# A change to a kernel

A Trainium2 kernel in raw Bass. Each change is traced through the code before it is run; then its result is given, and at the end why.

## The inputs

From the reference program:

~~~python
D_MODEL = 1024
BATCH = 1
SEQ = 512
DEPTH = 2
CHUNK = 64
HEAD_DIM = 64
N_HEADS = (D_MODEL // 2) // HEAD_DIM
N_KV_HEADS = N_HEADS // 4
Q_PER_KV = N_HEADS // N_KV_HEADS
ATTN_WIDTH = N_HEADS * HEAD_DIM
KV_WIDTH = N_KV_HEADS * HEAD_DIM
WINDOW = 128
WINDOW_CHUNKS = WINDOW // CHUNK
POOL_WINDOWS = (2, 4, 8, 16)
POOL_GROUPS = len(POOL_WINDOWS)
POOL_WIDTH = D_MODEL // 2
POOL_GROUP_DIM = POOL_WIDTH // POOL_GROUPS
D_FF = ((8 * D_MODEL // 3 + 255) // 256) * 256
IN_WIDTH = ATTN_WIDTH + 2 * KV_WIDTH + POOL_WIDTH + 2 * D_MODEL
ROPE_THETA = 10000.0
EPS = 1e-6
N_ADA = 9
kernel_name = "hybrid_swa_sink_pool_macaron_adaln"
_drawn_inputs = setup_inputs
def setup_inputs(seed: int = 0) -> dict:
    key = jax.random.key(seed)
    ks = jax.random.split(key, 20)
    f32 = jnp.float32
    def nrm(k, shape, scale):
        return jax.random.normal(k, shape, f32) * scale
    x = nrm(ks[0], (BATCH, SEQ, D_MODEL), 1.0)
    c = nrm(ks[1], (BATCH, D_MODEL), 1.0)
    start = jax.random.randint(ks[2], (BATCH, 1), 0, 64, dtype=jnp.int32) * CHUNK
    positions = start + jnp.arange(SEQ, dtype=jnp.int32)[None, :]
    return {
        "x": x,
        "c": c,
        "positions": positions,
        "w_ada": nrm(ks[3], (DEPTH, D_MODEL, N_ADA * D_MODEL), 0.5 * D_MODEL ** -0.5),
        "b_ada": nrm(ks[4], (DEPTH, N_ADA * D_MODEL), 0.02),
        "norm_g": 1.0 + nrm(ks[5], (DEPTH, 3, D_MODEL), 0.05),
        "w_ff1_up": nrm(ks[6], (DEPTH, D_MODEL, 2 * D_FF), D_MODEL ** -0.5),
        "w_ff1_down": nrm(ks[7], (DEPTH, D_FF, D_MODEL), D_FF ** -0.5),
        "w_in": nrm(ks[8], (DEPTH, D_MODEL, IN_WIDTH), D_MODEL ** -0.5),
        "q_norm_g": 1.0 + nrm(ks[9], (DEPTH, HEAD_DIM), 0.05),
        "k_norm_g": 1.0 + nrm(ks[10], (DEPTH, HEAD_DIM), 0.05),
        "sinks": nrm(ks[11], (DEPTH, N_HEADS), 0.5),
        "w_pool_grp": nrm(ks[12], (DEPTH, POOL_GROUPS, POOL_GROUP_DIM, POOL_GROUP_DIM), POOL_GROUP_DIM ** -0.5),
        "pool_scale": 1.0 + nrm(ks[13], (DEPTH, POOL_WIDTH), 0.1),
        "w_attn_o": nrm(ks[14], (DEPTH, ATTN_WIDTH, D_MODEL), ATTN_WIDTH ** -0.5),
        "w_pool_o": nrm(ks[15], (DEPTH, POOL_WIDTH, D_MODEL), POOL_WIDTH ** -0.5),
        "w_out": nrm(ks[16], (DEPTH, D_MODEL, D_MODEL), D_MODEL ** -0.5),
        "w_ff2_up": nrm(ks[17], (DEPTH, D_MODEL, 2 * D_FF), D_MODEL ** -0.5),
        "w_ff2_down": nrm(ks[18], (DEPTH, D_FF, D_MODEL), D_FF ** -0.5),
    }
def setup_inputs(seed=0):
    import zlib
    import numpy as np
    out = dict(_drawn_inputs(seed))
    spreads = {}
    factors = {'norm_g': 2.914, 'q_norm_g': 8.0, 'k_norm_g': 8.0, 'sinks': 8.0}
    for name, (base, spread) in spreads.items():
        noise = np.random.default_rng([zlib.crc32(name.encode()), seed]).standard_normal(out[name].shape)
        drawn = base * np.exp(spread * noise) if base else spread * noise
        out[name] = __import__('jax').numpy.asarray(drawn.astype(out[name].dtype))
    for name, factor in factors.items():
        out[name] = (out[name] * factor).astype(out[name].dtype)
    return out
~~~

## The kernel

This version passes the check below. Parts that the changes do not touch are left out, as marked.

~~~python
from contextlib import ExitStack
import numpy as np
import concourse.bass as bass
from concourse import mybir
F32 = mybir.dt.float32
F32R = mybir.dt.float32r
I32 = mybir.dt.int32
ALU = mybir.AluOpType
ACT = mybir.ActivationFunctionType
AX_X = mybir.AxisListType.X
P = 128
D = 1024
S = 512
DEPTH = 2
CHUNK = 64
N_CHUNKS = S // CHUNK
HEAD = 64
N_HEADS = 8
N_KV = 2
# ... lines 20 to 22 left out
D_FF = 2816
N_ADA = 9
EPS = 1e-6
ROPE_THETA = 10000.0
KT = D // P
JT = S // P
HALF_FT = D_FF // P // 2
ATTN_W = N_HEADS * HEAD
KV_W = N_KV * HEAD
POOL_W = D // 2
# ... lines 33 to 35 left out
STAGE_SLOTS, BANKS = 3, 5
STAGE_W = HALF_FT * 2 * P
HI_W = HALF_FT * P
AHEAD = 3
BLOCKS = 4
BLOCK_W = D // BLOCKS
# ... lines 42 to 45 left out
FF_TILES = 2 * HALF_FT + KT
# ... lines 47 to 50 left out
T_Y = T_GP + KT
T_OUT = T_Y + 2 * KT
MIX_TILES = T_OUT + KT
# ... lines 54 to 66 left out
FF_ADA = 3 * KT
ADA_PIECES = 3 * FF_ADA
FF_GROUPS = 3
ADA_GROUPS = 3 * FF_GROUPS
ADA_STEP = 3
SQ = 32
# ... lines 73 to 83 stand in the diff
ATT0 = T_P + 6
SOFT = 7 * N_CHUNKS
def soft_a(a):
    return 7 * a + 4
HALF = HEAD // 2
HEADS_W, HEADS_AT = 40, 8
K_ID, K_HEADS, K_FREQ, K_SIGN, K_CNT = 0, P, P + HEADS_W, P + HEADS_W + 1, P + HEADS_W + 2
# ... lines 91 to 97 left out
ROUND = 12582912.0
SIN_MAX = 3.1415925
# ... lines 100 to 112 left out
def trunk(nc, x, c, positions, w_ada, b_ada, norm_g, w_ff1_up, w_ff1_down, w_in, q_norm_g, k_norm_g,
          sinks, w_pool_grp, pool_scale, w_attn_o, w_pool_o, w_out, w_ff2_up, w_ff2_down, consts, out):
    ctx = ExitStack()
    with ctx:
        place = [nc.sbuf_base + (-nc.sbuf_base) % 64]
        def region(nbytes):
            at = place[0]
            place[0] += nbytes + (-nbytes) % 32
            return at
        def at(name, shape, dt, offset):
            return nc.alloc_sbuf_tensor_at(name, shape, dt, offset=offset)
        KB2 = S * 4
        r_stage = region(STAGE_SLOTS * STAGE_W * 4)
        r_hi = region(BANKS * HI_W * 4)
        r_x = region(KT * KB2)
        r_u = region(2 * KT * KB2)
        r_h = region(2 * HALF_FT * KB2)
        r_g = region(KT * KB2)
        r_e = region(4 * KB2)
        r_a = region(3 * (PAD + S) * 4)
        r_misc = region(7 * KB2)
# ... lines 134 to 139 left out
        x_rows = at("x_rows", [P, JT, D], F32, r_u)
        out_rows = at("out_rows", [P, JT, D], F32, r_u + KT * KB2)
        h_hi = at("h_hi", [P, HALF_FT, S], F32R, r_h)
        h_lo = at("h_lo", [P, HALF_FT, S], F32R, r_h + HALF_FT * KB2)
        LO = HALF_FT - KT
# ... lines 145 to 148 left out
        x_sq = [at(f"x_sq{i}", [P, D], F32, o) for i, o in enumerate((r_h + 5 * KT * BLOCK_W * 4, r_a))]
# ... lines 150 to 175 left out
        ada_stage = [at(f"ada_stage{i}", [P, D], F32, o) for i, o in enumerate((r_e, r_e + D * 4, r_a))]
        ada_acc = at("ada_acc", [P, D], F32, region(D * 4))
        ada_turned = at("ada_turned", [P, D // 2], F32, r_a + D * 4)
        ada_part = at("ada_part", [P, FF_GROUPS * ADA_SUMS], F32, region(FF_GROUPS * ADA_SUMS * 4))
        ada_quads = at("ada_quads", [SQ, 4, FF_GROUPS * ADA_SUMS], F32, region(4 * FF_GROUPS * ADA_SUMS * 4))
        block_rows = [at(f"block_rows{i}", [P, P], F32, r + 4 * KB2 + i * P * 4) for i in range(2)]
        consts_s = at("consts_s", [P, K_W], F32, region(K_W * 4))
        ones = at("ones", [P, 1], F32, region(32))
        rows = at("rows", [P, DEPTH, P], F32, r_g)
        c_rows = at("c_rows", [KT, P], F32, r_g + DEPTH * P * 4)
# ... lines 186 to 189 left out
        bias_t = at("bias_t", [P, START_TILES], F32, region(START_TILES * 4))
        x_ss = at("x_ss", [P, JT], F32, region(32))
        vec = at("vec", [P, DEPTH, N_ROWS], F32, region(DEPTH * N_ROWS * 4))
        lay = at("lay", [P, N_ROWS], F32, region(N_ROWS * 4))
        sink_all = at("sink_all", [P, DEPTH, 4], F32, region(DEPTH * 16))
        neg_sink = at("neg_sink", [P, 4], F32, region(32))
        c_act = at("c_act", [P, KT], F32, region(KT * 4))
        ada_sum = at("ada_sum", [P, N_ADA * KT], F32, region(N_ADA * KT * 4))
        shift_b = at("shift_b", [P, 3, 2, KT], F32, region(6 * KT * 4))
        gate_v = at("gate_v", [P, KT], F32, region(KT * 4))
        scale = at("scale", [P, 3, KT], F32, region(3 * KT * 4))
# ... lines 201 to 206 stand in the diff
        sink_d = at("sink_d", [P, 2, 4], F32, region(32))
        e_sum = at("e_sum", [P, 2, 4], F32, region(32))
        e_sink = at("e_sink", [P, 2, 4], F32, region(32))
        den = at("den", [P, 4], F32, region(32))
        inv_den = at("inv_den", [P, 4], F32, region(32))
        edge = at("edge", [P, PAD], F32, region(PAD * 4))
# ... lines 213 to 219 left out
        bank = [ctx.enter_context(nc.psum_tensor(f"bank{i}", [P, S], F32)) for i in range(BANKS)]
        ps5, ps6, ps7 = [ctx.enter_context(nc.psum_tensor(f"ps{i}", [P, S], F32)) for i in (5, 6, 7)]
        def out_bank(t):
            return (ps5, ps6, ps7, bank[2], bank[0], bank[1])[t % OUT_BANKS]
# ... lines 224 to 227 left out
        def sem(name):
            return ctx.enter_context(nc.semaphore(name))
# ... lines 230 to 248 left out
        silu_ready = sem("silu_ready")
        h_hi_ready = sem("h_hi_ready")
        h_lo_ready = sem("h_lo_ready")
        x_updated = sem("x_updated")
        squared = sem("squared")
# ... lines 254 to 259 stand in the diff
        u_lo_ready = sem("u_lo_ready")
        half_done = sem("half_done")
        gate_step = sem("gate_step")
        vec_step = sem("vec_step")
        ada_used = sem("ada_used")
        ada_summed = sem("ada_summed")
# ... lines 266 to 312 left out
        def tiles_before(l, i, half=0):
            return l * TILES + (0, 2 * FF_TILES, 2 * FF_TILES + MIX_TILES)[i] + half * FF_TILES
        def loads_before(l, i, half=0):
            per = (0, 2 * FF_LOADS, 2 * FF_LOADS + len(MIX_LOADS))
            return l * (LOADS // STAGE_SLOTS) + per[i] // STAGE_SLOTS + half * (FF_LOADS // STAGE_SLOTS)
        def x_before(l, i, half=0):
            return l * (2 * KT + 3 * HX) + (0, KT + HX, KT + 2 * HX)[i] + half * KT
        def event(l, i):
            return 3 * l + i
        def products_before(l, i, half):
            return l * 4 * HALF_FT + (0, 0, 2)[i] * HALF_FT + half * HALF_FT
        def pieces_before(l, i, half=0):
            return l * ADA_PIECES + (0, 2 * FF_ADA, 2 * FF_ADA)[i] + half * FF_ADA
        def turn_sets(l, i, half):
            if half:
                return [range(FF_GROUPS)] if i == 0 else []
            return [range(1), range(1, FF_GROUPS)] if i == 0 or l < DEPTH - 1 else [range(1)]
        def turns_before(l, i, half=0):
            return 5 * l + (0, 3, 3)[i] + 2 * half
        def ff_pieces(l, i, half):
            if i == 0:
                return FF_ADA
            return (FF_ADA if l < DEPTH - 1 else KT) * (1 - half)
        def groups_before(l, i, half=0):
# ... lines 337 to 343 stand in the diff
        def ff_load_of(n):
            return n // 2, n % 2
        MIX_LOAD_OF = {t + j: (i, j) for i, (t, k) in enumerate(MIX_LOADS) for j in range(k)}
        def depth(kind, n):
            if kind == "ff":
                return KT if n < 2 * HALF_FT or n >= FF_TILES else HALF_FT
            return QPK if T_Y <= n < T_OUT else KT
# ... lines 351 to 378 left out
        N_LATE = 16 * (2 * DEPTH + 1)
        block = ctx.enter_context(nc.Block())
        @block.sync
        def _(sp):
            def ff_half(l, i, half, up, down):
# ... lines 384 to 386 left out
                for n in range(FF_LOADS):
# ... lines 388 to 397 left out
                    elif n < HALF_FT:
                        up_load(up_v, l, half, n)
                    else:
                        m = 2 * (n - HALF_FT)
                        sp.dma_start(dst[:, :, :], down_v[l, :, half * HALF_FT:(half + 1) * HALF_FT, m * P:(m + 2) * P]
# ... lines 403 to 409 left out
            def up_load(up_v, l, half, n):
                s = n % STAGE_SLOTS
                dst = stage[s][:, :].rearrange("p (k c) -> p k c", c=2 * P)
                at = (half * HALF_FT + n) * P
# ... lines 414 to 416 left out
            def unit_load(u):
                src = w_ada.rearrange("l (k p) n -> l p k n", p=P)
                for i, (v, b) in enumerate(unit_blocks(u)):
                    sp.dma_start(ada_block[unit_at(u) + i][:, :, :],
                                 src[0, :, :, v * D + b * BLOCK_W:v * D + (b + 1) * BLOCK_W]).then_inc(unit_in[u], 16)
# ... lines 422 to 425 left out
            def ada_piece(l, i, half, a):
                g, k = divmod(a, KT)
# ... lines 428 to 434 left out
                sp.dma_start(ada_stage[a % ADA_SLOTS][:, :], src[l + (i > 0 and g > 0), k, :, v * D:(v + 1) * D]
                             ).then_inc(ada_in[a % ADA_SLOTS], 16)
            def mix(l):
# ... lines 438 to 441 left out
                for n, (t, k) in enumerate(MIX_LOADS):
# ... lines 443 to 446 left out
                    else:
                        last = sum(MIX_LOADS[n - STAGE_SLOTS]) - 1
# ... lines 449 to 457 left out
                    elif t == T_K:
# ... lines 459 to 465 left out
                    elif t < T_Y:
                        col = P_OFF + (t - T_P) * P
                        sp.dma_start(dst[:, :, 0:k * P], in_v[l, :, :, col:col + k * P]).then_inc(loaded[s], LOADED)
                    elif t < T_OUT:
# ... lines 470 to 475 left out
                    else:
                        sp.dma_start(dst[:, :, :], out_v[l, :, :, (t - T_OUT) * P:(t - T_OUT + 2) * P]
# ... lines 478 to 492 left out
            for l in range(DEPTH):
# ... lines 494 to 498 left out
            for t in range(2 * JT):
                h, j = divmod(t, JT)
                sp.wait_ge((turned_kept, turned_kept_act)[t % 2], t // 2 + 1)
                half = slice(h * D // 2, (h + 1) * D // 2)
# ... lines 503 to 505 left out
        def _(pool):
# ... lines 507 to 511 left out
            def window_sums(l, g):
# ... lines 513 to 516 left out
                for i in range(g + 1):
# ... lines 518 to 521 left out
                    nc.gpsimd.tensor_tensor(pool_s[i % 2][:, PAD:], src[:, PAD:], src[:, PAD - step:PAD + S - step],
                                            ALU.add).then_inc(pool_step, 1)
                    src = pool_s[i % 2]
            nc.gpsimd.memset(ones[:, :], 1.0).then_inc(pads_zeroed, 1)
# ... lines 526 to 529 left out
            for i in range(DEPTH):
# ... lines 531 to 533 left out
            for row, src in ((C_QG, q_norm_g), (C_KG, k_norm_g)):
                for i in range(DEPTH):
# ... lines 536 to 539 left out
            for l in range(DEPTH):
# ... lines 541 to 552 left out
                for half in range(2):
                    for n in range(FF_TILES - AHEAD * (l == DEPTH - 1 and half == 1)):
                        low_part("ff", tiles_before(l, 2, half), n + AHEAD)
        @block.scalar
        def _(act):
# ... lines 558 to 563 left out
            def square(e, step):
                m, frames = ((step, slice(0, S)) if step < KT - 2
                             else (KT - 2 + (step - KT) % 2, slice(0, FH) if step < KT else slice(FH, S)))
                act.wait_ge(x_updated, x_before(*divmod(e, 3)) - HX + step + 1)
                added = {KT - 1: KT - 2, KT: KT - 3, KT + 1: KT - 1}.get(step, step - 1)
                if added > 0:
# ... lines 570 to 584 stand in the diff
            def ff_half(l, i, half):
                tiles, loads = tiles_before(l, i, half), loads_before(l, i, half)
                for n in range(FF_TILES):
                    if tiles + n + AHEAD == START_TILES + 1:
                        act.wait_ge(bias_summed, 1)
                    if START_TILES < tiles + n + AHEAD < DEPTH * TILES:
                        round_weights("ff", tiles, loads, n + AHEAD)
                    if n < 2 * HALF_FT and n % 2 == 0:
# ... lines 593 to 599 left out
                            bias = bias_t[:, n:n + 1]
                        nc.scalar.activation(silu[:, j % 2, :], bank[n % BANKS][:, :], ACT.Silu, bias=bias
                                             ).then_inc(silu_ready, 1)
                    if l + i + half == 0 and n == 2:
                        positions_load()
                    if l + i + half == 0 and n == 15:
# ... lines 606 to 611 stand in the diff
                act.wait_ge(u_lo_ready, U_STEPS)
                act.dma_start(pos_i[:, :], positions[0].partition_broadcast(P)).then_inc(late_in, 16)
                with nc.allow_non_contiguous_dma(reason="eight sinks"):
                    for i in range(DEPTH):
                        for t in range(2):
                            act.dma_start(sink_all[t * CHUNK:(t + 1) * CHUNK, i, :],
                                          sinks[i].rearrange("(b t) -> t b", t=2)[t].partition_broadcast(CHUNK)
                                          ).then_inc(late_in, 16)
            def attend(l, a):
# ... lines 621 to 623 left out
                if a < N_CHUNKS:
                    keys = slice(0, CHUNK) if a == 0 else slice(0, 2 * CHUNK)
                    act.wait_ge(soft_step, l * SOFT + soft_a(a))
                    for b in range(4):
                        nc.scalar.activation(probs[a % 2][:, b, keys], ps5[:, b * P:(b + 1) * P][:, keys], ACT.Exp,
                                             scale=nw_y[:, 4 * a + b:4 * a + b + 1], bias=neg_max[:, a % 2, b:b + 1],
                                             accum_out=e_sum[:, a % 2, b:b + 1]).then_inc(exp_ready, 1)
                    nc.scalar.activation(e_sink[:, a % 2, :], sink_d[:, a % 2, :], ACT.Exp).then_inc(exp_ready, 1)
            def mix(l):
                tiles, loads = tiles_before(l, 1), loads_before(l, 1)
                for n in range(MIX_TILES):
# ... lines 635 to 649 left out
                    if T_P + 2 <= n <= T_P + 5:
                        g = n - T_P - 2
                        act.wait_ge(pool_grouped, l * 4 + g + 1)
                        nc.scalar.activation(h_hi[:, 4 + g, :], ps5[:, :], ACT.Copy, scale=lay[:, C_POOL + g:C_POOL + g + 1]
# ... lines 654 to 663 left out
                        if 3 <= g < KT:
                            act.wait_ge(k_ready, 2 * (l + 1))
                        nc.scalar.activation(dst, bank[n % BANKS][:, :], ACT.Tanh, scale=0.5
                                             ).then_inc(gate_read, 1)
                    if ATT0 <= n < ATT0 + N_CHUNKS + 2:
# ... lines 669 to 674 stand in the diff
            act.dma_start(c_rows[:, :], c.rearrange("b (r c) -> (b r) c", c=P)).then_inc(c_in, 16)
            act.wait_ge(pads_zeroed, 1)
            nc.scalar.activation(x_ss[:, 0:1], ones[:, :], ACT.Silu).then_inc(table_ready, 1)
            for j in range(JT):
                act.wait_ge(x_in[j], 16)
# ... lines 680 to 685 left out
                if j == 1:
                    act.wait_ge(c_turned, 1)
                    nc.scalar.activation(c_act[:, :], ps5[:, 0:KT], ACT.Silu).then_inc(act_step, 1)
# ... lines 689 to 721 left out
            for l in range(DEPTH):
# ... lines 723 to 731 left out
            for t in range(1, 2 * JT, 2):
                h, j = divmod(t, JT)
                act.wait_ge(turned, KT + t + 1)
                nc.scalar.activation(out_rows[:, j, h * D // 2:(h + 1) * D // 2], out_bank(t)[:, :], ACT.Copy
                                     ).then_inc(turned_kept_act, 1)
        @block.vector
        def _(dve):
            def rsqrt_step(count, src, columns, over, step):
                v, y, t = nw_v[:, columns], nw_y[:, columns], nw_t[:, columns]
                if step:
                    dve.wait_ge(newton, count + step)
                if step == 0:
                    ins = nc.vector.tensor_scalar(v, src, 1.0 / over, EPS, ALU.mult, ALU.add)
                elif step == 1:
                    ins = nc.vector.tensor_scalar(y.bitcast(I32), v.bitcast(I32), 1, None, ALU.logical_shift_right)
                elif step == 2:
                    ins = nc.vector.tensor_scalar(y.bitcast(I32), y.bitcast(I32), -1.0, float(0x5F3759DF),
                                                  ALU.mult, ALU.add)
                elif step % 3 == 0:
                    ins = nc.vector.tensor_tensor(t, y, y, ALU.mult)
                elif step % 3 == 1:
                    ins = nc.vector.scalar_tensor_tensor(t, t, -0.5, v, ALU.mult, ALU.mult)
                else:
                    ins = nc.vector.scalar_tensor_tensor(y, t, 1.5, y, ALU.add, ALU.mult)
                ins.then_inc(newton, 1)
# ... lines 757 to 760 left out
            def vectors(l, i):
# ... lines 762 to 766 left out
                nc.vector.tensor_tensor(both, ada_sum[:, first:first + 2 * KT], lay[:, C_ADA + first:C_ADA + first + 2 * KT],
                                        ALU.add).then_inc(vec_step, 1)
                dve.wait_ge(vec_step, count + 1)
                nc.vector.scalar_tensor_tensor(scale[:, i, :], shift_b[:, i, 1, :], 1.0,
                                               lay[:, C_NORM + i * KT:C_NORM + (i + 1) * KT], ALU.add, ALU.mult
                                               ).then_inc(vec_step, 1)
            def make_gate(l, i, half):
                at = 3 * i * KT
                count = 6 * l + 2 * i
                dve.wait_ge(ada_added, turns_before(l, i) + (1, 0, 1)[i])
                nc.vector.tensor_tensor(gate_v[:, :], ada_sum[:, at:at + KT], lay[:, C_ADA + at:C_ADA + at + KT], ALU.add
                                        ).then_inc(gate_step, 1)
                dve.wait_ge(gate_step, count + 1)
                nc.vector.tensor_scalar(gate[:, i, :], gate_v[:, :], 0.5, None, ALU.mult).then_inc(gate_step, 1)
                dve.wait_ge(gate_step, count + 2)
# ... lines 782 to 790 stand in the diff
                def scaled(q):
                    h, k = divmod(q, KT)
                    if k == 0:
                        dve.wait_ge(rstd_spread, (l * 3 + i) * 2 + h + 1)
                    if q >= XS_SLOTS:
                        dve.wait_ge(u_lo_ready, base + q - XS_SLOTS + 1)
                    frames = slice(h * FH, (h + 1) * FH)
                    nc.vector.scalar_tensor_tensor(xs[:, q % XS_SLOTS, :], x_t[:, k, frames], scale[:, i, k:k + 1],
                                                   (ps6, ps7)[h][:, frames], ALU.mult, ALU.mult).then_inc(xs_ready, 1)
                def low(q):
                    h, k = divmod(q, KT)
                    part = u_hi[:, k, h * FH:(h + 1) * FH]
                    dve.wait_ge(u_hi_ready, base + q + 1)
                    nc.vector.scalar_tensor_tensor(u_lo[:, k, h * FH:(h + 1) * FH], xs[:, q % XS_SLOTS, :],
                                                   shift_b[:, i, 0, k:k + 1], part, ALU.add, ALU.subtract
                                                   ).then_inc(u_lo_ready, 1)
                dve.wait_ge(vec_step, vec_before(l, i) + 2)
                for q in range(U_STEPS):
                    scaled(q)
                    if q:
                        low(q - 1)
# ... lines 812 to 819 stand in the diff
                nc.vector.scalar_tensor_tensor(x_t[:, m, frames], product[:, frames], gate[:, i, m:m + 1],
                                               x_t[:, m, frames], ALU.mult, ALU.add).then_inc(x_updated, 1)
            def update_x(l, i, half, m, n, tiles):
                dve.wait_ge(tile_done, tiles + n + DONE)
                update(i, m, bank[n % BANKS], slice(0, S))
                if half == (i != 1) and m >= 2 and event(l, i) + 1 < 3 * DEPTH:
                    add_squares(event(l, i) + 1, m - 1)
            def add_squares(e, step):
                m = KT - 2 if step >= KT - 2 else step
                frames = slice(0, S) if step < KT - 2 else slice(0, FH) if step == KT - 2 else slice(FH, S)
# ... lines 830 to 833 left out
                nc.vector.tensor_tensor(sq_sum[:, frames], sq_sum[:, frames], squares[:, frames], ALU.add
                                        ).then_inc(squares_added, 1)
            def close_first(l, i):
                e, last = event(l, i) + 1, event(l, i) + 1 == 3 * DEPTH
                for j in range(2):
                    dve.wait_ge(half_done, 6 * l + 2 * i + j + 1)
                    update(i, KT - 2 + j, bank[j], slice(0, FH))
                    if not last:
                        add_squares(e, KT - 3 + j)
            def close_second(l, i, j, done):
                dve.wait_ge(tile_done, done + j)
                update(i, KT - 2 + j, bank[BANKS - 2 + j], slice(FH, S))
            def to_next(l, i, done):
                stats(*divmod(event(l, i) + 1, 3), 0)
                close_second(l, i, 0, done)
                add_squares(event(l, i) + 1, KT - 1)
                normalise(*divmod(event(l, i) + 1, 3), lambda: close_second(l, i, 1, done))
            def ada_piece(l, i, half, a):
# ... lines 852 to 854 left out
                if k == 0:
                    nc.vector.tensor_scalar(ada_acc[:, :], ada_stage[a % ADA_SLOTS][:, :], c_k, None, ALU.mult
                                            ).then_inc(ada_used, 1)
                else:
                    dve.wait_ge(ada_used, count)
                    nc.vector.scalar_tensor_tensor(ada_acc[:, :], ada_stage[a % ADA_SLOTS][:, :], c_k, ada_acc[:, :],
                                                   ALU.mult, ALU.add).then_inc(ada_used, 1)
            def sum_group(l, i, half, g, first):
                dve.wait_ge(ada_used, pieces_before(l, i, half) + (g + 1) * KT)
                for q in range(2):
# ... lines 865 to 867 left out
                    nc.vector.transpose(ada_turned[:, :], ada_acc[:, q * D // 2:(q + 1) * D // 2]).then_inc(ada_summed, 1)
                    dve.wait_ge(ada_summed, done + 1)
                    at = (g - first) * ADA_SUMS + q * ADA_SUMS // 2
                    nc.vector.tensor_reduce(ada_part[:, at:at + ADA_SUMS // 2],
                                            ada_turned[:, :].rearrange("p (j r) -> p j r", r=SQ), AX_X, ALU.add
                                            ).then_inc(ada_summed, 1)
            def add_quarters(l, i, half, t, groups):
                n, count = len(groups) * ADA_SUMS, turns_before(l, i, half) + t
                dve.wait_ge(ada_summed, 4 * (groups_before(l, i, half) + groups[-1] + 1))
                for b in range(4):
                    ins = nc.vector.tensor_copy(ada_quads[:, b, 0:n], ada_part[b * SQ:(b + 1) * SQ, 0:n])
                ins.then_inc(ada_kept, 1)
# ... lines 880 to 882 left out
                for q in range(4):
                    ins = nc.vector.tensor_reduce(ada_sum[q * SQ:(q + 1) * SQ, at:at + len(groups) * KT], quads[:, q, :, :],
                                                  AX_X, ALU.add)
                ins.then_inc(ada_added, 1)
            def ff_half(l, i, half):
                tiles = tiles_before(l, i, half)
                count = products_before(l, i, half)
                for n in range(FF_TILES):
                    if n < 2 * HALF_FT and n % 2 == 1:
# ... lines 892 to 896 left out
                        if l + i + half == 0 and n < START_TILES:
                            if j == 0:
                                dve.wait_ge(bias_ready, 1)
                            ins = nc.vector.scalar_tensor_tensor(prod[:, j % 2, :], bank[n % BANKS][:, :], bias_t[:, n:n + 1],
                                                                 silu[:, j % 2, :], ALU.add, ALU.mult)
                        else:
                            ins = nc.vector.tensor_tensor(prod[:, j % 2, :], silu[:, j % 2, :], bank[n % BANKS][:, :], ALU.mult)
                        ins.then_inc(product_ready, 1)
# ... lines 905 to 909 left out
                    if n >= 2 * HALF_FT and (half == 0 or n < FF_TILES - 2):
                        update_x(l, i, half, n - 2 * HALF_FT, n, tiles)
                    elif n == FF_TILES - 2:
# ... lines 913 to 930 left out
            def rotate(l, t):
# ... lines 932 to 937 left out
                nc.vector.scalar_tensor_tensor(rope_a[:, :], src[:, :], lay[:, g:g + 1], cos_t[:, :], ALU.mult, ALU.mult
                                               ).then_inc(rope_step, 1)
                for h in range(2):
                    to, other = slice(h * HEAD, (h + 1) * HEAD), slice((1 - h) * HEAD, (2 - h) * HEAD)
                    ins = nc.vector.scalar_tensor_tensor(rope_b[to, :], src[other, :], lay[other, g:g + 1], sin_t[other, :],
                                                         ALU.mult, ALU.mult)
                ins.then_inc(rope_step, 1)
                dve.wait_ge(rope_step, count + 2)
                if t == T_K:
                    nc.vector.tensor_tensor(k_sum[:, :], rope_a[:, :], rope_b[:, :], ALU.add).then_inc(rope_step, 1)
                else:
                    v = "p (c q) -> p c q"
                    nc.vector.tensor_tensor(q_rot[:, :, t, :], rope_a[:, :].rearrange(v, q=CHUNK),
                                            rope_b[:, :].rearrange(v, q=CHUNK), ALU.add).then_inc(rope_step, 1)
            def qk_factors(l):
# ... lines 953 to 957 left out
                for h in range(2):
                    r = slice(h * HEAD, (h + 1) * HEAD)
                    nc.vector.tensor_scalar(v_q[r, :, :, :], turned_sums[r, :, :, 4 * h:4 * h + 4], HEAD * EPS, None, ALU.add)
                    ins = nc.vector.tensor_scalar(v_k[r, :, :], turned_sums[r, h, :, 8:12:2], 1.0 / HEAD, EPS, ALU.mult, ALU.add)
                ins.then_inc(newton, 1)
                for step in range(1, NEWTON):
                    rsqrt_step(count, None, slice(0, 40), HEAD, step)
                dve.wait_ge(newton, count + NEWTON)
                y_k = nw_y[:, 4 * N_CHUNKS:].rearrange("p (j g) -> p j g", g=N_KV).unsqueeze(3)
                wide = rstd_b[:, :].rearrange("p (j h g c) -> p h j g c", h=2, g=N_KV, c=HALF)
                for h in range(2):
                    ins = nc.vector.tensor_copy(wide[:, h, :, :, :], y_k.to_broadcast([P, JT, N_KV, HALF]))
                ins.then_inc(k_widened, 1)
# ... lines 971 to 976 left out
            def pool_mix(l, g):
                dve.wait_ge(pool_step, l * 10 + (g + 1) * (g + 2) // 2)
                s, own, count = pool_s[g % 2], pool_in[g % 2], (l * 4 + g) * 3
                nc.vector.tensor_tensor(edge[:, :], s[:, PAD:2 * PAD], consts_s[:, K_CNT + g * PAD:K_CNT + (g + 1) * PAD],
                                        ALU.mult).then_inc(pool_mixed, 1)
                nc.vector.scalar_tensor_tensor(own[:, 2 * PAD:], s[:, 2 * PAD:], 1.0 / POOL_WINDOWS[g],
                                               own[:, 2 * PAD:], ALU.mult, ALU.subtract).then_inc(pool_mixed, 1)
# ... lines 984 to 986 left out
            def pool_out(l, g):
                dve.wait_ge(pool_hi, l * 4 + g + 1)
                nc.vector.scalar_tensor_tensor(h_lo[:, LO + 4 + g, :], ps5[:, :], lay[:, C_POOL + g:C_POOL + g + 1],
                                               h_hi[:, 4 + g, :], ALU.mult, ALU.subtract).then_inc(pool_lo, 1)
            def attend(l, a):
# ... lines 992 to 994 left out
                if a < N_CHUNKS:
# ... lines 996 to 1001 left out
                    nc.vector.tensor_tensor(row_max[:, :], row_max[:, :], nw_y[:, 4 * a:4 * a + 4], ALU.mult).then_inc(soft_step, 1)
                    dve.wait_ge(soft_step, at_a - 2)
                    nc.vector.scalar_tensor_tensor(neg_max[:, a % 2, :], row_max[:, :], -1.0, neg_sink[:, :],
                                                   ALU.mult, ALU.min).then_inc(soft_step, 1)
# ... lines 1006 to 1020 left out
                if a < N_CHUNKS:
# ... lines 1022 to 1025 left out
                    nc.vector.reciprocal(inv_den[:, :], den[:, :]).then_inc(soft_step, 1)
# ... lines 1027 to 1031 left out
            def merged(l, n, tiles):
# ... lines 1033 to 1035 left out
                if which == 0:
# ... lines 1037 to 1040 left out
                    nc.vector.scalar_tensor_tensor(merge[:, 0, :], gate_a[:, m, :], 1.0, bank[n % BANKS][:, :],
                                                   ALU.add, ALU.mult).then_inc(mix_read, 1)
                    return
                nc.vector.scalar_tensor_tensor(merge[:, 1, :], gate_p[m][:, :], 1.0, bank[n % BANKS][:, :],
                                               ALU.add, ALU.mult).then_inc(mix_read, 1)
                dve.wait_ge(mix_read, l * READS + 1 + (n - T_Y) + 1)
                nc.vector.tensor_tensor(merge[:, 0, :], merge[:, 0, :], merge[:, 1, :], ALU.add).then_inc(merge_step, 2)
# ... lines 1048 to 1052 left out
            def mix(l):
                tiles = tiles_before(l, 1)
                dve.wait_ge(lo_ready, tiles + AHEAD)
                for n in range(MIX_TILES):
# ... lines 1057 to 1062 left out
                    if n == 0:
                        nc.vector.tensor_scalar(neg_sink[:, :], sink_all[:, l, :], -1.0, None, ALU.mult).then_inc(sink_ready, 1)
# ... lines 1065 to 1068 left out
                    if n == T_V:
                        read_tile(tiles, n, v_t[:, :])
                        dve.wait_ge(qk_summed, (l + 1) * 5)
                        nc.vector.tensor_copy(qk_rows[:, :], ps5[:, 0:P]).then_inc(qk_kept, 1)
# ... lines 1073 to 1089 left out
            def angle_step(step):
                dve.wait_ge(setup_step, DEPTH + step)
                if step == 0:
                    dve.wait_ge(late_in, N_LATE)
                    ins = nc.vector.tensor_copy(angle[:, :], pos_i[:, :])
                elif step == 1:
                    ins = nc.vector.tensor_scalar(angle[:, :], angle[:, :], consts_s[:, K_FREQ:K_FREQ + 1], None, ALU.mult)
                elif step == 2:
                    ins = nc.vector.tensor_scalar(turns[:, :], angle[:, :], float(1.0 / (2 * np.pi)), ROUND, ALU.mult, ALU.add)
                elif step == 3:
                    ins = nc.vector.tensor_scalar(turns[:, :], turns[:, :], ROUND, None, ALU.subtract)
                elif step < 7:
                    ins = nc.vector.scalar_tensor_tensor(angle[:, :], turns[:, :], -(TWO_PI_1, TWO_PI_2, TWO_PI_3)[step - 4],
                                                         angle[:, :], ALU.mult, ALU.add)
                else:
                    ins = nc.vector.tensor_scalar(angle[:, :], angle[:, :], SIN_MAX, -SIN_MAX, ALU.min, ALU.max)
                ins.then_inc(setup_step, 1)
            def unit_vectors(u):
# ... lines 1108 to 1113 left out
                if u == BLOCKS:
                    summed = ps5[:, 0:P].rearrange("p (k r) -> p k r", r=SQ)[:, :, 0]
                    nc.vector.tensor_tensor(shift_b[:, 0, 0, 0:PLAIN], summed, bias[:, 0, 0:PLAIN], ALU.add).then_inc(first_vec, 1)
                    return
                k = slice(2 * u, 2 * u + 2)
                if u < 2:
                    nc.vector.tensor_tensor(shift_b[:, 0, 1, k], ps5[:, 0:2], bias[:, 1, k], ALU.add).then_inc(first_vec, 1)
                else:
                    summed = ps5[:, 0:P].rearrange("p (v k r) -> p v k r", v=2, r=SQ)[:, :, :, 0]
                    nc.vector.tensor_tensor(shift_b[:, 0, :, k], summed, bias[:, :, k], ALU.add).then_inc(first_vec, 1)
                dve.wait_ge(first_vec, 2 * u + 1)
                nc.vector.scalar_tensor_tensor(scale[:, 0, k], shift_b[:, 0, 1, k], 1.0, lay[:, C_NORM + 2 * u:C_NORM + 2 * u + 2],
                                               ALU.add, ALU.mult).then_inc(first_vec, 1)
            def unit_xs(u):
                dve.wait_ge(first_vec, 2 * u + 2)
                for k in (2 * u, 2 * u + 1):
# ... lines 1130 to 1133 left out
                    nc.vector.scalar_tensor_tensor(x_full(k)[:, :], x_t[:, k, :], scale[:, 0, k:k + 1], ps6[:, :],
                                                   ALU.mult, ALU.mult).then_inc(xs_ready, 2)
# ... lines 1136 to 1138 left out
            def first_low(k):
                dve.wait_ge(u_hi_ready, 2 * ((k - PLAIN) % KT) + 2)
                nc.vector.scalar_tensor_tensor(u_lo[:, k, :], x_full(k)[:, :], shift_b[:, 0, 0, k:k + 1], u_hi[:, k, :],
                                               ALU.add, ALU.subtract).then_inc(u_lo_ready, 2)
            def bias_column():
                dve.wait_ge(bias_turned, 1)
                nc.vector.tensor_copy(bias_t[:, :], ps5[:, 0:P].rearrange("p (n r) -> p n r", r=SQ)[:, :, 0]).then_inc(bias_ready, 1)
# ... lines 1146 to 1156 left out
            dve.wait_ge(setup_step, DEPTH)
# ... lines 1158 to 1181 left out
            def angles_done():
# ... lines 1183 to 1185 left out
                nc.vector.tensor_tensor(cos_t[:, :], cos_t[:, :], cos_t[:, :], ALU.mult).then_inc(setup_step, 1)
                dve.wait_ge(setup_step, DEPTH + 10)
                nc.vector.tensor_scalar(cos_t[:, :], cos_t[:, :], -2.0, 1.0, ALU.mult, ALU.add).then_inc(setup_step, 1)
# ... lines 1189 to 1212 left out
        def _(pe):
# ... lines 1214 to 1266 left out
            def norm_spread(l, i, h):
                pe.wait_ge(newton, newton_before(norm_call(l, i, h) + 1))
# ... lines 1269 to 1301 left out
            def ff_half(l, i, half):
# ... lines 1303 to 1305 left out
                def one(n):
# ... lines 1307 to 1311 left out
                    else:
                        pe.wait_ge(x_updated, x_count + n - BANKS - 2 * HALF_FT + 1)
# ... lines 1314 to 1317 left out
                    else:
                        tile("ff", base, n, *h_parts(),
                             before=(lambda k: pe.wait_ge(h_lo_ready, count + k + 1)) if n == 2 * HALF_FT else None)
# ... lines 1321 to 1354 left out
            def group_pool(l, g):
# ... lines 1356 to 1360 left out
                mm(ps5[:, :], pool_w[:, g, :], pool_in[g % 2][:, PAD:], start=True, stop=True).then_inc(pool_grouped, 1)
# ... lines 1362 to 1389 left out
            def mix(l):
                base, x_count = tiles_before(l, 1), x_before(l, 1)
                for n in range(FIRST, MIX_TILES - 2):
# ... lines 1393 to 1405 left out
                    else:
                        pe.wait_ge(x_updated, x_count + o - T_OUT + 1)
# ... lines 1408 to 1506 left out
            def bias_turn():
                pe.wait_ge(bias_kept, 1)
                nc.tensor.transpose(ps5[:, 0:P], block_rows[1][:, :], ident).then_inc(bias_turned, 1)
            pe.sem_inc(tile_done, BANKS)
            pe.wait_ge(c_in, 32)
            nc.tensor.transpose(ps5[:, 0:KT], c_rows[:, :], ident[0:KT, 0:KT]).then_inc(c_turned, 1)
# ... lines 1513 to 1523 left out
            pe.wait_ge(setup_step, DEPTH)
            pe.wait_ge(newton, newton_before(2))
# ... lines 1526 to 1550 left out
            def turn_out(p):
                for t in {1: range(0, 4), 2: range(4, 6), 3: range(6, 8)}[p]:
                    h, j = divmod(t, JT)
                    if t in (0, 4, 6):
                        pe.wait_ge(x_updated, x_before(DEPTH, 0) - {0: 4, 4: 2, 6: 0}[t])
# ... lines 1556 to 1585 left out
~~~

## The check

Each version is built for the chip and then run in the instruction-level simulator with its race detector on. The run must end, and the outputs must be finite and agree with the reference within bounds. A version can fail by a data race, a semaphore race, a deadlock, NaN or inf, wrong values, a read of memory that it has not written, or a refusal by the build. The simulator fills memory that was never written with NaN and refuses most reads of bytes that still belong to an earlier tile.

## Change 1, to the kernel above

~~~diff
--- before.py
+++ after.py
@@ -73,11 +73,12 @@
 ADA_SUMS = D // SQ
 SUM_STEPS = {ADA_STEP + (g + 1) * KT - 1: g for g in range(FF_GROUPS)}
 NEWTON = 12
+ROOT = 5
 VEC_STEPS = 1 + 3 * 2
 FH = S // 2
 HX = KT + 2
 XS_SLOTS = 8
-SUM_K, SPREAD_K, SUM_B_K, SPREAD_B_K = 4, 4, 1, 5
+SUM_K, SPREAD_K, SUM_B_K, SPREAD_B_K = 5, 4, 2, 5
 U_STEPS = 2 * KT
 FIRST = AHEAD
 OUT_BANKS = 6
@@ -201,6 +202,8 @@
         gate = at("gate", [P, 3, KT], F32, region(3 * KT * 4))
         nw_v = at("nw_v", [P, 40], F32, region(160))
         nw_y = at("nw_y", [P, 40], F32, region(160))
+        nw_s = at("nw_s", [P, 4], F32, region(32))
+        root_junk = at("root_junk", [P, 1], F32, region(32))
         nw_t = at("nw_t", [P, 40], F32, region(160))
         neg_max = at("neg_max", [P, 2, 4], F32, region(32))
         row_max = at("row_max", [P, 4], F32, region(32))
@@ -254,6 +257,8 @@
         squares_added = sem("squares_added")
         norm_summed = sem("norm_summed")
         newton = sem("newton")
+        rooted = sem("rooted")
+        root_table = sem("root_table")
         rstd_spread = sem("rstd_spread")
         xs_ready = sem("xs_ready")
         u_hi_ready = sem("u_hi_ready")
@@ -337,7 +342,9 @@
             return l * ADA_GROUPS + (0, 2 * FF_GROUPS, 2 * FF_GROUPS)[i] + half * FF_GROUPS
         CALLS = 7
         def newton_before(call):
-            return max(call - 1, 0) * NEWTON
+            if call < 2:
+                return 0
+            return NEWTON + sum(NEWTON if c % CALLS == 4 else ROOT for c in range(2, call))
         def norm_call(l, i, h):
             return CALLS * l + (0, 2, 5)[i] + h
         DONE = BANKS + 1
@@ -570,15 +577,26 @@
                     act.wait_ge(squares_added, (KT - 1) * (e - 1) + added)
                 nc.scalar.activation((squares if m else sq_sum)[:, frames], x_t[:, m, frames], ACT.Square
                                      ).then_inc(squared, 1)
+            def root_ready(e):
+                if e > 1:
+                    act.wait_ge(root_table, e - 1)
+                nc.scalar.activation(root_junk[:, :], ones[:, :], ACT.Sqrt).then_inc(root_table, 1)
+            def root(l, i, h):
+                e, c = event(l, i), slice(2 * h, 2 * h + 2)
+                act.wait_ge(newton, newton_before(norm_call(l, i, h)) + 1)
+                nc.scalar.activation(nw_s[:, c], nw_v[:, c], ACT.Sqrt).then_inc(rooted, 1)
             def square_tile(e, m):
                 square(e, m)
                 if m == KT - 1:
+                    root(*divmod(e, 3), 0)
                     square(e, KT)
             def round_u(l, i):
                 for q in range(U_STEPS):
                     h, k = divmod(q, KT)
                     if q == 3:
                         square(event(l, i), KT + 1)
+                    if q == 5:
+                        root(l, i, 1)
                     act.wait_ge(xs_ready, (l * 3 + i) * U_STEPS + q + 1)
                     nc.scalar.activation(u_hi[:, k, h * FH:(h + 1) * FH], xs[:, q % XS_SLOTS, :], ACT.Identity,
                                          bias=shift_b[:, i, 0, k:k + 1]).then_inc(u_hi_ready, 1)
@@ -606,6 +624,8 @@
                         act.wait_ge(setup_step, DEPTH + 8)
                         nc.scalar.activation(sin_t[:, :], angle[:, :], ACT.Sin).then_inc(act_step, 1)
                         nc.scalar.activation(cos_t[:, :], angle[:, :], ACT.Sin, scale=0.5).then_inc(act_step, 1)
+                    if n == 2 * HALF_FT + 1 and half == 1 and event(l, i) + 1 < 3 * DEPTH:
+                        root_ready(event(l, i) + 1)
                     if n >= 2 * HALF_FT and half == 1 and event(l, i) + 1 < 3 * DEPTH:
                         square_tile(event(l, i) + 1, n - 2 * HALF_FT)
             def positions_load():
@@ -669,6 +689,8 @@
                         attend(l, n - ATT0)
                     if T_P <= n < T_Y:
                         round_weights("mix", tiles, loads, n + AHEAD)
+                    if n == T_OUT + 1:
+                        root_ready(event(l, 1) + 1)
                     if n >= T_OUT:
                         square_tile(event(l, 1) + 1, n - T_OUT)
             act.dma_start(consts_s[:, :], consts).then_inc(c_in, 16)
@@ -782,9 +804,25 @@
             def stats_step(l, i, h, step):
                 if step == 0:
                     dve.wait_ge(norm_summed, 2 * (event(l, i) - 1) + h + 1)
-                rsqrt_step(newton_before(norm_call(l, i, h)), ps5[:, 2 * h:2 * h + 2], slice(2 * h, 2 * h + 2), D, step)
+                c = slice(2 * h, 2 * h + 2)
+                v, y, t = nw_v[:, c], nw_y[:, c], nw_t[:, c]
+                if step == 1:
+                    dve.wait_ge(rooted, 2 * (event(l, i) - 1) + h + 1)
+                elif step:
+                    dve.wait_ge(newton, newton_before(norm_call(l, i, h)) + step)
+                if step == 0:
+                    ins = nc.vector.tensor_scalar(v, ps5[:, c], 1.0 / D, EPS, ALU.mult, ALU.add)
+                elif step == 1:
+                    ins = nc.vector.reciprocal(y, nw_s[:, c])
+                elif step == 2:
+                    ins = nc.vector.tensor_tensor(t, y, y, ALU.mult)
+                elif step == 3:
+                    ins = nc.vector.scalar_tensor_tensor(t, t, -0.5, v, ALU.mult, ALU.mult)
+                else:
+                    ins = nc.vector.scalar_tensor_tensor(y, t, 1.5, y, ALU.add, ALU.mult)
+                ins.then_inc(newton, 1)
             def stats(l, i, h):
-                for step in range(NEWTON):
+                for step in range(ROOT):
                     stats_step(l, i, h, step)
             def normalise(l, i, last_update=None):
                 base = (l * 3 + i) * U_STEPS
@@ -812,8 +850,8 @@
                     if last_update:
                         if q == 2:
                             last_update()
-                        if 4 <= q < 4 + NEWTON // 3:
-                            for step in range(3 * (q - 4), 3 * (q - 4) + 3):
+                        if 4 <= q < 7:
+                            for step in ((0,), (1, 2), (3, 4))[q - 4]:
                                 stats_step(l, i, 1, step)
                 low(U_STEPS - 1)
             def update(i, m, product, frames):
~~~

### Trace

1. Hunks in order.
 - Constants: `ROOT = 5`; `SUM_K` 4→5, `SUM_B_K` 1→2.
 - SBUF: new `nw_s` and `root_junk`, 32 bytes each per partition.
 - Semaphores: new `rooted`, `root_table`.
 - `newton_before`: 12 for the first norm, then 12 per q/k call and 5 per norm call.
 - ScalarE: `root_ready` (dummy Sqrt) and `root` (Sqrt of `nw_v` into `nw_s`). Calls sit in `square_tile`, `round_u` at `q == 5`, `ff_half` at `2 * HALF_FT + 1`, and `mix` at `T_OUT + 1`.
 - VectorE: `stats_step` becomes five steps, and `normalise` spreads them over q = 4, 5, 6.

2. Call numbering. `norm_call` gives 0,1 | 2,3 | 5,6 for layer 0 and 7,8 | 9,10 | 12,13 for layer 1. Calls 4 and 11 are left for q/k, and both satisfy `c % CALLS == 4`. The bases are 12 for call 2, 17 for 3, 22 for 4, 34 for 5, 39 for 6, 44 for 7, 49 for 8, 54 for 9, 59 for 10, 64 for 11, 76 for 12 and 81 for 13. The first norm contributes 12, and `pe.wait_ge(newton, newton_before(2))` still gives 12. The count that `qk_factors` takes is in omitted lines; its printed steps still make twelve increments, starting with `ins.then_inc(newton, 1)`, matching the reserved 12. `norm_spread` waits for `newton_before(norm_call(l, i, h) + 1)`: 17 for call 2, exactly five steps after 12.

3. The five steps, event 1, h=0, base 12. Step 0 waits `norm_summed` 1, writes `nw_v[:, 0:2]`, newton 13. ScalarE's root waits `newton_before(2) + 1` = 13, reads `nw_v`, writes `nw_s`, rooted 1. Step 1 waits rooted `2 * 0 + 0 + 1` = 1 and writes y, newton 14. Step 2 waits 14, t = y². Step 3 waits 15, t = -0.5·t·v. Step 4 waits 16, y = (t+1.5)·y, newton 17. Every same-engine read-after-write has a semaphore wait; the Trainium skill's VectorE page says that DRAIN does not make it safe. The algebra is one Newton step from 1/sqrt(v).

4. Are values good enough? The ScalarE page measures sqrt within 58 ULP on [1,2), with a looser generation budget of 65536 ULP. Even a relative error near 0.004 becomes about 1.5·e², some 2e-5, after the Newton step; the measured error leaves fp32 rounding only. v is a mean square plus 1e-6, hence positive, so neither reciprocal nor sqrt meets zero or a negative.

5. Does each `rooted` number have one producer? Events 1 to 5 each call `root(...,0)` once in `square_tile` at m = 7, then `root(...,1)` once in `round_u`. The counts run 1,2 | 3,4 | ... | 9,10, matching `2 * (event - 1) + h + 1`. Event 6 is fenced by `event(l, i) + 1 < 3 * DEPTH`. The main-loop calls of `round_u` are omitted; the existing `square(event(l, i), KT + 1)` would index event 0 negatively, and the first norm has its own `unit_xs` path, so the same domain applies. Only ScalarE increments `rooted`, and only VectorE increments `newton` in print.

6. `root_table`: e=1 comes from ff (0,0,1), 2 from mix, 3 from ff (0,2,1), 4 from ff (1,0,1), 5 from mix. From e = 2 the wait is for e-1, so rewrites of `root_junk` are ordered. `ones` is covered by `act.wait_ge(pads_zeroed, 1)` at the start of ScalarE. The dummy's value is never read.

7. Can the h=0 chain lock? `close_first` has issued both first-half updates and additions 5 and 6. ScalarE squares tile 7's first half (waiting x_updated 8 of this event, additions 6), then blocks in root for newton 13. VectorE step 0 needs PE's sum, which needs first-half squares already issued. VectorE then needs only root. `square(e, KT)` needs the ninth update, from `close_second(l, i, 0, done)`, after stats; then `add_squares(..., KT - 1)` needs that square. No edge points backward: ScalarE's root precedes exactly the square that depends on VectorE finishing stats.

8. PE for h=0: the lines using `SUM_K` and `SPREAD_K` are left out. If sum and spread sat in one tile, 5 against 4 would invert them. The first setting had both at 4, which would have put a full 12-step chain between two adjacent positions, so separate tiles are more natural; this remains unseen. Index 5 exists in depth 8 (mix) and depth 11 (ff down).

9. The h=1 chain, by q. VectorE q=2: scaled(2), low(1), `last_update()`, the tenth update. ScalarE q=3: `square(..., KT + 1)` needs that update and addition 7, already issued in `to_next`; then u_hi for q=3 and q=4. VectorE q=4: scaled(4), low(3) needs u_hi 4, available before ScalarE's root; then step 0 waits the second sum. PE issues that at its position 2; low parts 0 to 3 are already issued, so it can get there. ScalarE at q=5 waits newton 18, which step 0 supplies. VectorE q=5: scaled(5), then low(4), needing u_hi from ScalarE q=4, before root; step 1 then waits rooted 2. Could low(5) lock? It comes at q=6, after root, when ScalarE has resumed. Steps 3 and 4 run at q=6, newton 22. `scaled(8)` waits for the second `rstd_spread`; PE reaches position 5 with low(5) issued at q=6, and low(6) at q=7.

10. Memory hazards. `nw_s` rewritten next event: ScalarE waits the new step 0, whose count lies above the old reciprocal's increment. `nw_v` rewritten by q/k or the next event: VectorE has waited on both `rooted` values, so the Sqrt reads are complete. Does step 1, waiting only `rooted`, overwrite y too early? ScalarE's root waited newton past every earlier step, so earlier y writes are behind it transitively. From event 2 on, PE's read of the previous y is behind the `rstd_spread` wait in `scaled`. For q/k's y, ScalarE's Exp reads it as `scale`; root comes later on that strict FIFO, and step 1 waits on its `rooted` increment. VectorE's waits for `exp_ready` lie in omitted lines; `den` needs `e_sum`, so that consumption must be ordered there, and the old chain overwrote the same columns in the same place.

11. PSUM and legality. Only step 0 reads ps5, under the same `norm_summed` wait, and later spreads wait for the completed call. Sqrt and reciprocal operands are fp32 SBUF, full partitions, at partition 0. Both new sets of scratch total 64 bytes; the SBUF total cannot be formed from the printed regions. Table switches are inserted by the back end, and Square is a cheap filler function, per the ScalarE page.

12. Weighing: no fault follows from printed lines. The riskiest new access is ScalarE's read of `nw_v` in `root(l, i, 1)` in the middle of `round_u`, closed by `act.wait_ge(newton, newton_before(norm_call(l, i, h)) + 1)` with step 0 at q=4. The leftover risk is a deadlock from the unseen PE positions of `SUM_K` and `SPREAD_K`. The forecast is a pass.

Verdict before the run: it passes the check (chance of passing: 83 in 100).

### Result

The version passed the check. It also gave the right result on a Trainium2 chip.

## Why change 1 passed

A near version deadlocked:

~~~text
DeadlockException: Deadlock detected!
simulate(): machine quiescent with 49 timeline(s) still parked — deadlock:
  core 0 I-1077: parked on SemWait { wait: SyncWait { sync_type: semaphore, id: 126, ant_name: Some("hi_ready"), wait_mode: sem_ge_imm, wait_value: Some(64), wait_reg: None }, receive_overhead_ns: 35 }
  core 0 I-1827: parked on SemWait { wait: SyncWait { sync_type: semaphore, id: 133, ant_name: Some("x_updated"), wait_mode: sem_ge_imm, wait_value: Some(17), wait_reg: None }, receive_overhead_ns: 4 }
[cut]
~~~

From that version to this one:

~~~diff
--- before.py
+++ after.py
@@ -589,7 +589,7 @@
                 square(e, m)
                 if m == KT - 1:
+                    root(*divmod(e, 3), 0)
                     square(e, KT)
             def round_u(l, i):
-                root(l, i, 0)
                 for q in range(U_STEPS):
                     h, k = divmod(q, KT)
~~~

The place most likely to break is the first-half root between two ScalarE squares. In `to_next`, VectorE issues `stats(..., 0)` before `close_second(l, i, 0, done)`. Its step 1 waits on `rooted`, so the root must be issued before anything on ScalarE that needs `close_second`'s update. `square(e, KT)` is such an instruction: it waits for `x_before(...) - HX + KT + 1`, which for event 1 is 18 - 10 + 9 = 17. In this version `root(*divmod(e, 3), 0)` stands just before it.

The near version issued the root at the head of `round_u`, after that square. ScalarE then waits for update nine, VectorE waits for `rooted` 1 before making update nine, and neither moves. The message shows `x_updated` with `wait_value: Some(17)`, likely this square at I-1827. The wait on `hi_ready` 64 at I-1077 is likely downstream; the message is cut and does not name the pair.

The second root at `q == 5` is safe: step 0 comes at VectorE q=4, and `low(4)` needs only the u_hi that ScalarE issued before it. The deciding rule, that an in-order queue must not place a producer behind a wait that depends on it, rests on the code's order and the Trainium skill's PSUM page, which calls the ScalarE and VectorE queues strict FIFO.

The trace in hindsight. The forecast was right. Step 7 decided it: it names the ninth update, places root ahead of `square(e, KT)`, and finds no backward edge. The near version's `x_updated` wait for 17 fits that reading, though the cut message does not show the `rooted` wait. Two side remarks do not hold. Step 11 credits the ScalarE page with calling Square a cheap filler function, but that page names relu, copy, identity and abs as the fillers and lists square under a 1 ULP budget. Step 5 says the existing square would index event 0 negatively, but for step `KT + 1` its `x_updated` target is 0 - 10 + 9 + 1 = 0 and its `squares_added` target is -7 + 7 = 0. Neither remark carries the verdict. Step 2's bases, step 5's `rooted` counts and step 9's newton 18 and 22 recount correctly. Step 8's guess at the PE positions of `SUM_K` and `SPREAD_K`, step 9's "its position 2", and step 10's reliance on unprinted `exp_ready` waits rested on left-out lines. The pass settles that those positions do not deadlock in this version; the chip's right result supports the values argued in step 4.

To carry over. When one step of a chain moves to another in-order engine, list what already stands ahead of it on that queue and check that none of those waits needs an instruction the waiting engine issues only after the chain.
